# A change to a kernel

A Trainium2 kernel in Tile. Each change is traced through the code before it is run; then its result is given, and at the end why.

## The inputs

From the reference program:

~~~python
D_MODEL = 1024
BATCH = 1
SEQ = 1024
DEPTH = 1
D_MIX = D_MODEL
RET_WIDTH = D_MIX // 4
SSM_WIDTH = D_MIX // 4
ATT_WIDTH = D_MIX // 2
RET_DK = 64
RET_DV = 64
RET_HEADS = RET_WIDTH // RET_DV
RET_CHUNK = 128
SSM_CPG = 16
SSM_GROUPS = SSM_WIDTH // SSM_CPG
SSM_STATE = 64
ATT_HEAD_DIM = 64
ATT_HEADS = ATT_WIDTH // ATT_HEAD_DIM
ATT_KV_HEADS = 2
ATT_GQ = ATT_HEADS // ATT_KV_HEADS
KV_WIDTH = ATT_KV_HEADS * ATT_HEAD_DIM
ATT_WINDOW = 128
ATT_BLOCK = 128
D_IN = 4 * RET_WIDTH + SSM_WIDTH + ATT_WIDTH + 2 * KV_WIDTH
N_EXPERTS = 16
EXPERT_FF = 2 * D_MODEL
EC_FACTOR = 2
DEEPNORM_ALPHA = (2.0 * DEPTH) ** 0.25
DEEPNORM_BETA = (8.0 * DEPTH) ** -0.25
LN_EPS = 1e-5
NEG_INF = -1e30
kernel_name = "hybrid_retention_s5_swa_ec_encoder"
~~~

The reference program's inputs, by name, type and shape:

~~~text
x: float32 [1, 1024, 1024]
ln_in_g: float32 [1024]
ln_in_b: float32 [1024]
w_in: float32 [1, 1024, 2048]
ret_theta: float32 [1, 2, 4]
ssm_lambda_re: float32 [1, 2, 16, 64]
ssm_lambda_im: float32 [1, 2, 16, 64]
ssm_log_step: float32 [1, 2, 16]
ssm_b_re: float32 [1, 16, 64, 16]
ssm_b_im: float32 [1, 16, 64, 16]
ssm_c_re: float32 [1, 2, 16, 16, 64]
ssm_c_im: float32 [1, 2, 16, 16, 64]
ssm_d: float32 [1, 256]
ssm_w_glu: float32 [1, 256, 256]
ssm_b_glu: float32 [1, 256]
attn_sink: float32 [1, 8]
w_out: float32 [1, 1024, 1024]
ln1_g: float32 [1, 1024]
ln1_b: float32 [1, 1024]
router_w: float32 [1, 1024, 16]
exp_w_gate: float32 [1, 16, 1024, 2048]
exp_w_up: float32 [1, 16, 1024, 2048]
exp_w_down: float32 [1, 16, 2048, 1024]
ln2_g: float32 [1, 1024]
ln2_b: float32 [1, 1024]
~~~

## The kernel

This version passes the check below. Parts that the changes do not touch are left out, as marked.

~~~python
from contextlib import ExitStack
import numpy as np
import concourse.bass as bass
import concourse.tile as tile
from concourse import mybir
from concourse.masks import make_identity
F32 = mybir.dt.float32
F32R = mybir.dt.float32r
I32 = mybir.dt.int32
U32 = mybir.dt.uint32
BF16 = mybir.dt.bfloat16
AF = mybir.ActivationFunctionType
OP = mybir.AluOpType
# ... lines 14 to 16 left out
P = 128
L = 1024
D = 1024
NT = L // P
KC = D // P
E = 16
# ... lines 23 to 29 left out
def bcast(ap, n):
    return bass.AP(tensor=ap.tensor, offset=ap.offset, ap=[[0, P], [1, n]])
# ... lines 32 to 35 left out
def split(K, hi, lo, src, scale=None, lo_eng=None):
    nc = K.nc
    eng = lo_eng or nc.vector
    if scale is None:
        nc.scalar.activation(hi, src, AF.Copy)
        eng.tensor_tensor(lo, src, hi.bitcast(F32), OP.subtract)
    else:
        nc.scalar.activation(hi, src, AF.Copy, scale=scale)
        eng.scalar_tensor_tensor(lo, src, scale, hi.bitcast(F32), op0=OP.mult, op1=OP.subtract)
# ... lines 45 to 49 left out
    return [x.rearrange("p (c f) -> p c f", c=per)[:, c % per, a:b] for x in units[c // per]]
def constants(K, I):
    nc, cp = K.nc, K.consts
    K.ident = cp.tile([P, P], F32, name="ident")
# ... lines 54 to 60 stand in the diff
class Plan:
    def __init__(self):
        self.items = []
    def at(self, place, fn):
        self.items.append((place, len(self.items), fn))
    def run(self):
        for _, _, fn in sorted(self.items, key=lambda x: x[:2]):
            fn()
class Box(dict):
    def put(self, name, fn):
        return lambda: self.__setitem__(name, fn())
# ... lines 72 to 80 stand in the diff
        self.u[i] = u[:, 0, :], u[:, 1, :]
    def low(self, i):
        hi, lo = self.u[i]
        self.K.nc.vector.tensor_tensor(lo, self.raw[:, i, :], hi.bitcast(F32), OP.subtract)
def token_slice(t):
    half, i = divmod(t, NT // 2)
    return half, slice(i * P, (i + 1) * P)
class Norm:
    def __init__(self, K, I, pool, t):
        self.K, self.I, self.pool, self.t = K, I, pool, t
    def load(self, held=False):
        if self.t > 1:
            self.x = self.pool.tile([P, D], F32, name="x", bufs=3)
        else:
            self.x = self.K.uT[:, self.t].rearrange("p a b -> p (a b)")
        if held:
            self.K.nc.vector.memset(self.x[:, 0:1], 0.0)
        n = 1 if self.t else 2
        for i in range(n):
# ... lines 100 to 133 stand in the diff
    def lows(self, c0=0, c1=KC):
        half, ts = token_slice(self.t)
# ... lines 136 to 142 stand in the diff
        self.K.nc.vector.scalar_tensor_tensor(self.x, self.x, self.mv[:, 0:1], self.K.g0, op0=OP.subtract, op1=OP.mult)
    def shift(self):
        self.K.nc.vector.scalar_tensor_tensor(self.x, self.x, self.rs[:, 1:2], self.K.b0, op0=OP.mult, op1=OP.add)
    def store(self):
        self.K.nc.sync.dma_start(self.K.h_dram[self.t], self.x)
    def turn(self, q):
        self.pt = getattr(self, "pt", {})
        pt = self.pt[q] = self.K.ptp.tile([P, 4, P], F32, name="tp")
        for c in range(4):
            self.K.nc.tensor.transpose(pt[:, c, :], self.x[:, (q * 4 + c) * P:(q * 4 + c + 1) * P], self.K.ident)
    def parts(self, q):
        K = self.K
        half, ts = token_slice(self.t)
        hi, lo = (K.hT[s][half][:, q * 4:q * 4 + 4, ts] for s in range(2))
        split(K, hi, lo, self.pt.pop(q))
class Project:
    def __init__(self, K, pool, W, t):
        self.K, self.pool, self.W, self.t = K, pool, W, t
    def part(self, c0, c1):
        K, (half, ts) = self.K, token_slice(self.t)
        if c0 == 0:
            self.ps = K.pmm.tile([P, 512], F32, name="mm")
        for c in range(c0, c1):
            w = self.W[c // 4].u[c // 2 % 2]
            b = [x.rearrange("p (c f) -> p c f", c=2)[:, c % 2, :] for x in w]
            mm3(K.nc, self.ps, [K.hT[s][half][:, c, ts] for s in range(2)], b, c == 0, c == KC - 1)
    def whole(self, x, c0, c1):
        if c0 == 0:
            self.ps = self.K.pmm.tile([P, 512], F32, name="mm")
        for c in range(c0, c1):
            b = self.W[c // 4].raw[:, c // 2 % 2, c % 2 * 512:c % 2 * 512 + 512]
            self.K.nc.tensor.matmul(self.ps, x[:, c, :], b, start=c == 0, stop=c == KC - 1)
    def rows(self):
        nc, pool = self.K.nc, self.pool
        self.kt = pool.tile([P, 4, 64], F32, name="ktok", bufs=2)
        nc.scalar.activation(self.kt.rearrange("p a b -> p (a b)"), self.ps[:, 0:256], AF.Copy, scale=0.125)
        self.kv = pool.tile([P, 2, 256], F32, name="kv", bufs=2)
        nc.scalar.activation(self.kv[:, 1, :], self.ps[:, 256:512], AF.Copy)
    def decayed(self):
        self.k2 = self.pool.tile([P, 4, 2, 64], F32, name="k2", bufs=2)
        for h in range(4):
            for a in range(2):
                self.K.nc.scalar.activation(self.k2[:, h, a, :], self.kt[:, h, :], AF.Copy,
                                            scale=self.K.w2[:, h, a:a + 1])
    def turn(self):
        self.pt = self.K.ptp.tile([P, 4, P], F32, name="tp")
# ... lines 189 to 195 left out
    def sums(self):
        self.pk = self.K.psm.tile([P, 4, 64], F32, name="sm")
        for h in range(4):
            self.K.nc.tensor.matmul(self.pk[:, h, :], self.k2[:, h, :, :].rearrange("p a b -> p (a b)"),
                                    self.kv[:, 1, h * 64:(h + 1) * 64], start=True, stop=True)
    def state(self):
        K, t = self.K, self.t
        pkf = self.pk.rearrange("p a b -> p (a b)")
        if t < NT - 1:
            K.nc.scalar.activation(K.S[0:64, t + 1, :], pkf[0:64, :], AF.Copy)
        if t > 0:
            K.nc.scalar.activation(K.S[64:P, t - 1, :], pkf[64:P, :], AF.Copy)
# ... lines 208 to 214 stand in the diff
    lgf = lg.rearrange("p a b -> p (a b)")
    col = cp.tile([P, 2], F32, name="col")
    nc.gpsimd.iota(col[:, 0:1], pattern=[[1, 1]], base=P - 1, channel_multiplier=-1,
                   allow_small_or_imprecise_dtypes=True)
    nc.gpsimd.iota(col[:, 1:2], pattern=[[1, 1]], base=0, channel_multiplier=1,
                   allow_small_or_imprecise_dtypes=True)
    y, s, s2, acc, r, mn, ab = (small[:, i, :] for i in range(1, 8))
    po = nc.gpsimd
    def size():
        nc.scalar.activation(ab, th, AF.Abs)
        nc.scalar.activation(y, ab, AF.Exp, scale=-1.0)
    ops = [size,
           lambda: nc.vector.tensor_scalar(r, y, 2.0, None, op0=OP.add),
           lambda: nc.vector.reciprocal(r, r),
           lambda: nc.vector.tensor_tensor(s, y, r, OP.mult),
           lambda: nc.vector.tensor_tensor(s2, s, s, OP.mult),
           lambda: po.tensor_scalar(acc, s2, 1.0 / 17, 1.0 / 15, op0=OP.mult, op1=OP.add)]
    for n in (13, 11, 9, 7, 5, 3, 1):
        ops.append(lambda: po.tensor_tensor(acc, acc, s2, OP.mult))
        ops.append(lambda n=n: po.tensor_scalar(acc, acc, 1.0 / n, None, op0=OP.add))
    ops += [lambda: po.tensor_tensor(acc, acc, s, OP.mult),
            lambda: po.tensor_scalar(mn, th, 0.0, None, op0=OP.min),
            lambda: po.tensor_scalar(acc, acc, -2.0, None, op0=OP.mult),
            lambda: po.tensor_tensor(lgf, acc, mn, OP.add)]
    ops += [lambda a=a: po.tensor_tensor(K.w2[:, :, a], lg[:, a, :], col[:, a:a + 1].to_broadcast([P, 4]), OP.mult)
            for a in range(2)]
    def decays():
# ... lines 242 to 248 stand in the diff
    nc.gpsimd.iota(it[:, 0, :], pattern=[[1, P]], base=0, channel_multiplier=-1, allow_small_or_imprecise_dtypes=True)
    nc.gpsimd.iota(it[0:64, 2, :], pattern=[[1, P]], base=1, channel_multiplier=0, allow_small_or_imprecise_dtypes=True)
    nc.gpsimd.iota(it[64:P, 2, :], pattern=[[-1, P]], base=P, channel_multiplier=0, allow_small_or_imprecise_dtypes=True)
    K.dmat = cp.tile([P, 4, P], F32, name="dmat")
    K.wq = cp.tile([P, 4, P], F32, name="wq")
    ops = [lambda: nc.vector.tensor_scalar(it[:, 1, :], it[:, 0, :], -1.0, 0.0, op0=OP.mult, op1=OP.max),
           lambda: nc.vector.tensor_scalar(it[:, 0, :], it[:, 0, :], 0.0, None, op0=OP.max)]
    for h in range(4):
        ops.append(lambda h=h: nc.vector.tensor_scalar(K.dmat[:, h, :], it[:, 1, :], lg[:, 1, h:h + 1], None, op0=OP.mult))
        ops.append(lambda h=h: nc.vector.scalar_tensor_tensor(K.dmat[:, h, :], it[:, 0, :], lg[:, 0, h:h + 1],
                                                              K.dmat[:, h, :], op0=OP.mult, op1=OP.add))
    for a in range(2):
        r = slice(a * 64, (a + 1) * 64)
        for h in range(4):
            ops.append(lambda r=r, a=a, h=h: nc.vector.tensor_scalar(K.wq[r, h, :], it[r, 2, :], lg[r, a, h:h + 1], None,
# ... lines 264 to 267 left out
    return ops, exps
def retention_state(K):
    nc, S, ops = K.nc, K.S, []
    def step(r, c, n):
        tmp = K.ret.tile([P, 4, 64], F32, name="stmp", bufs=2)
        nc.vector.tensor_tensor(tmp[r], S[r, c, :].rearrange("p (h e) -> p h e", h=4),
                                K.dec[r, :, None].to_broadcast([64, 4, 64]), OP.mult)
        nc.vector.tensor_tensor(S[r, n, :], S[r, n, :], tmp[r].rearrange("p a b -> p (a b)"), OP.add)
    for a in range(2):
        for i in range(1, NT - 1):
            c, n = (i, i + 1) if a == 0 else (NT - 1 - i, NT - 2 - i)
            ops.append(lambda r=slice(a * 64, (a + 1) * 64), c=c, n=n: step(r, c, n))
    return ops[0:NT - 2], ops[NT - 2:]
class Turned:
    def __init__(self, K, units, m, half):
        self.K, self.units, self.m, self.half = K, units, m, half
    def part(self, c0, c1):
        K = self.K
        if c0 == 0:
            self.ps = K.pmm.tile([P, 512], F32, name="mm")
        for c in range(c0, c1):
            mm3(K.nc, self.ps, cols([self.units.u[self.m]], c, KC, P, 0, P),
                [K.hT[s][self.half][:, c, :] for s in range(2)], c == 0, c == KC - 1)
def query_rows(K, p, m, half):
    K.nc.scalar.activation(K.QT[:, m, half * 512:(half + 1) * 512], p.ps, AF.Copy)
class Chunk:
    def __init__(self, K, t):
        self.K, self.t, self.ts = K, t, slice(t * P, (t + 1) * P)
    def load(self):
        self.kv = self.K.retB.tile([P, 2, 256], F32, name="kv", bufs=3)
        self.K.nc.sync.dma_start(self.kv, self.K.kv_dram[self.t])
    def gate_part(self, units, c0, c1):
        K, (half, ts) = self.K, token_slice(self.t)
# ... lines 301 to 309 left out
        K = self.K
# ... lines 311 to 314 left out
    def decays(self):
        self.K.nc.vector.tensor_tensor(self.q, self.q, self.K.wq, OP.mult)
    def scores(self):
        K = self.K
# ... lines 319 to 321 left out
            pS = K.pat.tile([P, 2, P], F32, name="at")
# ... lines 323 to 330 left out
        K, t = self.K, self.t
# ... lines 332 to 335 left out
    def stats(self):
        nc, pool = self.K.nc, self.K.retB
        st = pool.tile([P, 4, 6], F32, name="rst", bufs=2)
        self.mv = pool.tile([P, 4, 2], F32, name="rmv", bufs=2)
# ... lines 340 to 345 left out
        self.rs = pool.tile([P, 4], F32, name="rrs", bufs=2)
# ... lines 347 to 355 left out
        of = self.o.rearrange("p a b -> p (a b)")
        self.K.nc.vector.tensor_tensor(of, of, self.g, OP.mult)
    def turn(self):
        of = self.o.rearrange("p a b -> p (a b)")
        self.pt = self.K.ptp.tile([P, 4, P], F32, name="tp")
# ... lines 361 to 380 left out
class Params:
    def __init__(self, K, I, pool, work):
        self.K, self.pool, self.work = K, pool, work
# ... lines 384 to 386 left out
        for t, src in ((self.sm[:, 0:3], "ssm_lam"), (self.B, "ssm_b"), (self.C, "ssm_c")):
# ... lines 388 to 394 left out
        K.LT = K.s5small.tile([P, 2, 16, 16], F32, name="LT")
        K.A = K.s5small.tile([P, 2, 2, 2, 16], F32, name="A")
# ... lines 397 to 401 left out
    def angles(self):
        nc, ve, sm = self.K.nc, self.K.nc.vector, self.sm
        lr, li, ls = sm[:, 0], sm[:, 1], sm[:, 2]
        st, a, th, mag, n, r, ab, si, co = (sm[:, i] for i in range(3, 12))
# ... lines 406 to 409 left out
        ops = [size,
# ... lines 411 to 414 left out
        src = th
        for bits in (7, 11, 11, None):
# ... lines 417 to 424 left out
            src = r
# ... lines 426 to 433 left out
    def powers(self):
        ve, PA, sm = self.K.nc.vector, self.PA, self.sm
        mag, si, co = sm[:, 6], sm[:, 10], sm[:, 11]
        ops = [lambda: ve.tensor_tensor(PA[:, 0, :, 1], mag, co, OP.mult),
# ... lines 438 to 448 left out
    def jumps(self):
        K, ve = self.K, self.K.nc.vector
        LT = K.LT
        def pw(T, s):
            return [T[:, i, :, s] for i in range(2)]
        ops = []
# ... lines 455 to 466 left out
    def quotients(self):
# ... lines 468 to 471 left out
        T, M, A_, S_ = ve.tensor_tensor, OP.mult, OP.add, OP.subtract
        ops = [lambda: T(z, z, w_, OP.max),
# ... lines 474 to 496 left out
        K = self.K
# ... lines 498 to 514 left out
        pt = self.K.ptp.tile([P, 4, P], F32, name="tp")
# ... lines 516 to 521 left out
    def outputs(self, d, ri):
        K, ve, q = self.K, self.K.nc.vector, slice(d * 8, d * 8 + 8)
        T = self.PA if d == 0 else self.PD
# ... lines 525 to 534 left out
        K = self.K
# ... lines 536 to 546 left out
def s5_states_part(K, d, g2, q):
    pv = K.pat.tile([P, 4, P], F32, name="at")
# ... lines 549 to 552 left out
    for ri in range(2):
        src = pv[ri * 64:(ri + 1) * 64]
        dst = K.VS[g2 * 64:(g2 + 1) * 64, ri, :, d * 8 + q * 4:d * 8 + q * 4 + 4, :]
        src = (src if d == 0 else src[:, :, ::-1]).rearrange("p q (b r) -> p r q b", r=16)
# ... lines 557 to 587 left out
def s5_states_store(K, d, ri):
    nc = K.nc
    SO = K.ast.tile([P, 8, P], F32, name="SO", tag="k4", bufs=3)
    src = K.VS[:, ri, :, d * 8:d * 8 + 8, :].rearrange("p r q b -> p q b r")
# ... lines 592 to 597 left out
class Lags:
    def __init__(self, K, I):
        self.K, self.w = K, {}
        self.dd = K.ast.tile([16, 16], F32, name="dd")
        K.nc.sync.dma_start(self.dd, I["ssm_d"])
    def load(self, g2, d, q):
        K = self.K
        w = K.ast.tile([P, 4, 9, 16], F32, name="WO", tag="k4", bufs=3)
        K.nc.sync.dma_start(w.rearrange("p a b c -> p a (b c)"), K.wo_dram[d][g2][:, q * 4:q * 4 + 4])
        bx = K.ast.tile([P, 4, 16], F32, name="BX", tag="q2", bufs=3)
        K.nc.sync.dma_start(bx, K.bx_dram[d][g2][:, q * 4:q * 4 + 4])
        self.w[g2, d, q] = w, bx
    def part(self, g2, d, q):
        K, (w, bx) = self.K, self.w.pop((g2, d, q))
        self.pk = K.pat.tile([P, 4, P], F32, name="at")
# ... lines 613 to 616 left out
    def put(self, g2, d, q):
        K = self.K
        if d == 1 and q == 0:
            self.kc = K.raw.tile([P, 8, 15, 16], F32, name="KC", tag="wraw")[0:16]
        src = self.pk[0:16].rearrange("p g (n c) -> p g n c", c=16)
# ... lines 622 to 628 left out
        K, nc = self.K, self.K.nc
# ... lines 630 to 636 left out
class Output:
    def __init__(self, K, I):
        self.K, self.I, self.x, self.pg, self.pt, self.glu, self.py, self.yT = K, I, {}, {}, {}, {}, {}, None
    def space(self, pool):
        K, I, self.pool = self.K, self.I, pool
# ... lines 642 to 647 left out
        K, I = self.K, self.I
        K.nc.sync.dma_start(self.wg, I["ssm_w_glu"])
        K.nc.sync.dma_start(self.bg, I["ssm_b_glu"])
    def bias(self):
        self.K.nc.vector.tensor_scalar(self.hb, self.bg, 0.5, None, op0=OP.mult)
    def load(self, g2, q, pool, bufs):
        K, nc = self.K, self.K.nc
        gs = slice(q * 4, q * 4 + 4)
        xw = pool.tile([P, 2176], F32, name="MUW", tag="muw", bufs=bufs)
        x = xw[:, 0:1024].rearrange("p (a b) -> p a b", a=8)
        nc.sync.dma_start(x[:, 0:4], K.m_dram[g2][:, gs])
        nc.sync.dma_start(x[:, 4:8], K.u_dram[:, g2, gs])
        w = xw[:, 1024:2176].rearrange("p (d g c) -> p d g c", d=2, g=4)
        for d in range(2):
            nc.sync.dma_start(w[:, d], K.wo_dram[d][g2][:, gs])
        self.x[g2, q] = x, w
    def states(self, g2, q, pool, bufs):
        K, nc = self.K, self.K.nc
# ... lines 666 to 670 left out
        K = self.K
        x, w, z = self.x.pop((g2, q))
        py = self.py[g2, q] = K.pmm.tile([P, 4, P], F32, name="mm")
# ... lines 674 to 682 left out
        pt = self.K.ptp.tile([P, 4, P], F32, name="tp")
        for i in range(4):
            self.K.nc.tensor.transpose(pt[:, i, :], self.YG[:, q * 4 + i, m * P:(m + 1) * P], self.K.ident)
        self.pt[m, q] = pt
    def turned(self, m, q):
        if self.yT is None:
            self.yT = self.pool.tile([P, 2, 8, P], F32, name="yT", tag="muw", bufs=1)
        dst, pt = self.yT[:, m, q * 4:q * 4 + 4, :], self.pt.pop((m, q))
        if q:
            self.K.nc.vector.tensor_scalar(dst, pt, 0.5, None, op0=OP.mult)
        else:
            self.K.nc.scalar.activation(dst, pt, AF.Copy, scale=0.5)
# ... lines 695 to 700 left out
        K = self.K
        g = self.glu[m, q] = K.ast.tile([P, 4, P], F32, name="glu", tag="k4", bufs=3)
        K.nc.scalar.activation(g, self.pg.pop((m, q)), AF.Tanh, bias=self.hb[:, m:m + 1], scale=1.0)
    def mixed(self, m, q):
        K = self.K
# ... lines 706 to 723 left out
    pt = K.ptp.tile([P, 4, P], F32, name="tp")
# ... lines 725 to 730 left out
def attention_query(K, parts, u):
    qs, p = parts
    K.nc.vector.scalar_tensor_tensor(qs[:, 1], p.ps, K.qscale[:, u:u + 1], qs[:, 0].bitcast(F32), op0=OP.mult,
                                     op1=OP.subtract)
def attention_query_store(K, parts, u, half):
    qs = parts[0]
# ... lines 737 to 742 left out
class Matrix:
    def __init__(self, K, I):
        self.K, self.I, self.raw = K, I, {}
        K.WO = [], []
    def load(self, c):
        self.raw[c] = self.K.raw.tile([P, 2, 1024], F32, name="wraw")
        self.K.nc.sync.dma_start(self.raw[c], self.I["w_out"][:, c:c + 2, :])
    def high(self, c):
        K = self.K
        if c % 4 == 0:
            for s in range(2):
                K.WO[s].append(K.hy.tile([P, KC // 2, D], F32R, name=f"WO{s}", tag="hy"))
        K.nc.scalar.activation(K.WO[0][c // 4][:, c % 4, :], self.raw[c - c % 2][:, c % 2, :], AF.Copy)
    def low(self, c):
        K = self.K
        hi, lo = (K.WO[s][c // 4][:, c % 4, :] for s in range(2))
        K.nc.vector.tensor_tensor(lo, self.raw[c - c % 2][:, c % 2, :], hi.bitcast(F32), OP.subtract)
    def part(self, c):
        self.high(c)
        self.low(c)
class Rows:
    def __init__(self, K, I, pool):
# ... lines 765 to 773 stand in the diff
def awake(K, n):
    pt = K.ptp.tile([P, 4, P], F32, name="tp")
    for i in range(n):
        K.nc.tensor.transpose(pt[:, i % 4, :], K.ident, K.ident)
def front(K, I, pool, close):
    nc, F, X = K.nc, Plan(), Box()
    at = F.at
    def spread(place, step, fns):
        for i, fn in enumerate(fns):
            at(place + i * step, fn)
        return place + len(fns) * step
    def thirds(place, p, gap=2.05):
        for i, (c0, c1) in enumerate(((0, 3), (3, 6), (6, 8))):
            at(place + i * gap, lambda c0=c0, c1=c1: p.part(c0, c1))
    W = [Units(K, I["w_in"][i], s) for i, s in ((0, 0), (1, 1), (2, 0), (3, 1), (5, 0), (4, 1), (6, 0), (7, 0))]
    WK, WU, WQ, WA, WG, W6, W7 = W[0:2], W[2], W[3], W[4], W[5], W[6], W[7]
    X["c_work"], X["work"] = pool("s5work")
    X["c_s5a"], X["s5a"] = pool("s5a")
    K.uT = X["s5a"].tile([P, 2, 8, P], F32, name="uT")
    c_ln, ln = pool("ln_in", side="right")
# ... lines 794 to 809 stand in the diff
    norm[3].load()
# ... lines 811 to 824 stand in the diff
    at(8.7, lambda: WK[0].low(0))
    at(8.75, lambda: WK[0].low(1))
# ... lines 827 to 856 stand in the diff
    S0, T = 14.0, 7.5
    tables, exps = retention_tables(K)
    fill = par.angles() + par.powers() + par.quotients() + tables
    at(S0 + T * NT + 5.0, exps)
    slots = []
    for t in range(NT):
# ... lines 863 to 868 left out
        rest = (p.rows, p.decayed, p.turn, p.keys, p.sums, p.state)
        for gap, fn in zip((T + 0.05 if t > 1 else 6.95, T + (0.6 if t > 1 else 2.75), T + 2.0, T + 2.7, T + 5.3, T + 5.8) if t else REST0, rest):
            at(s + gap, fn)
        if t + 1 < NT:
            n = norm[t + 1]
            if t:
                if t > 1:
                    at(s + (0.0 if t > 2 else -0.6), n.gain)
                    at(s + (1.3 if t > 2 else -0.55), n.shift)
                at(s + 3.0, n.store)
                for gap, fn, q in zip((4.4, 4.9, 5.4, 5.7) if t > 1 else (6.25, 6.26, 6.27, 6.28),
                                      (n.turn, n.turn, n.parts, n.parts), (0, 1, 0, 1)):
                    at(s + gap, lambda fn=fn, q=q: fn(q))
        if t and t + 2 < NT:
            at(s + 2.6, norm[t + 2].stats)
        if t > 1 and t + 3 < NT:
            at(s + 6.0, norm[t + 3].load)
# ... lines 886 to 900 left out
    at(S0 + T * 5, WU.load)
    at(S0 + T * 6, WQ.load)
# ... lines 903 to 909 left out
        m, half = divmod(i, 2)
# ... lines 911 to 918 left out
        K.s5w = X["s5w"][1]
        K.win = [K.s5w.tile([P, 8, 2, 2, 64], F32, name=f"win{d}") for d in range(2)]
        K.U = K.s5w.tile([P, 2, 8, P], F32, name="U")
# ... lines 922 to 944 left out
        half, m = divmod(i, 2)
# ... lines 946 to 950 left out
        K.ast = X["ast"][1]
        X["s5v"] = pool("s5v")
        K.s5v = X["s5v"][1]
        K.VS = K.s5v.tile([P, 2, 16, 16, 8], F32, name="VS")
        K.qscale = K.ast.tile([P, 4], F32, name="qscale")
# ... lines 956 to 990 left out
        at(s, lambda k=k: lag().part(*k))
# ... lines 992 to 1061 left out
        K.KHL = [X["kv"][1].tile([P, 2, L], F32R, name=f"KHL{kv}") for kv in range(2)]
        K.AV = X["kv"][1].tile([P, NT, 2, 2, 64], F32R, name="AV")
        X["yo"] = pool("yo", side="right")
        K.YO = X["yo"][1].tile([P, 2, P, 8], F32, name="YO")
# ... lines 1066 to 1086 left out
    A = s
    K.Q = {}
    for i, place in enumerate((e2 + 1.1, where["o0"] + 1.7, where["K1"] + 3.0)):
        at(place, lambda i=i: attention_queries(K, i))
# ... lines 1091 to 1094 left out
        K.opy, K.y = X["opy"][1], {}
# ... lines 1096 to 1100 left out
        K.op, K.tk = X["op"][1], X["tk"][1]
        K.g1 = K.op.tile([P, D], F32, name="g1")
        K.b1 = K.op.tile([P, D], F32, name="b1")
# ... lines 1104 to 1111 left out
    def rows_done():
        close(X["yo"][0], X["kv"][0], K.c_hl0)
        X["hla"], X["xt"] = pool("hla", side="right", bufs=2), pool("xt", side="right")
        K.hla, K.xt = X["hla"][1], X["xt"][1]
        K.X.xF = K.xt.tile([P, KC, P], F32, name="xF", tag="xT0", bufs=2)
    def turns_done():
        close(*K.psums)
        K.psums = []
# ... lines 1120 to 1123 left out
        K.ptp, K.pmm = K.ptp2, K.pg
# ... lines 1125 to 1145 left out
    K.halves = {}
    for half in range(2):
# ... lines 1148 to 1151 left out
    for half in range(2):
# ... lines 1153 to 1158 left out
    K.Q[i] = K.ast.tile([P, 4, P], F32R, name="qs", tag="q2", bufs=3)
    K.nc.gpsimd.dma_start(K.Q[i], K.q_dram[c // 4][kv][:, :, c % 4])
def attention_space(K):
    t = [K.hl[0].tile([P, 2, 1024], F32, name="S", tag="whl", bufs=2).rearrange("p a b -> p (a b)") for _ in range(2)]
    K.score = [t[i // 5][:, i % 5 * 3 * P:(i % 5 + 1) * 3 * P] for i in range(10)]
def attention_consts(K, I, cp):
    nc, K.small = K.nc, cp
    K.R = cp.tile([P, 3 * P], F32, name="R")
# ... lines 1167 to 1172 left out
    K.sink = cp.tile([P, 8], F32, name="sink")
# ... lines 1174 to 1181 left out
    ps = K.at[i, g] = K.pat.tile([P, 512], F32, name="at")
    for s in range(2):
        K.nc.tensor.matmul(ps[:, :W], K.Q[i][:, g, :], KHL[:, s, k0:k0 + W], start=s == 0, stop=s == 1)
def attention_max(K, i, g):
    c, b0, _, W = attention_span(i)
    if g == 0:
        K.P[i] = [], K.small.tile([P, 5, 4], F32, name="asm", bufs=4)
    S, sm = K.P[i]
# ... lines 1190 to 1201 left out
    W, (S, sm) = attention_span(i)[3], K.P[i]
    K.nc.scalar.activation(S[g][:, :W], S[g][:, :W], AF.Exp, bias=sm[:, 1, g:g + 1], accum_out=sm[:, 2, g:g + 1])
def attention_sum(K, i):
    _, _, rs, es, rd = (K.P[i][1][:, k] for k in range(5))
# ... lines 1206 to 1208 left out
    W, (S, sm) = attention_span(i)[3], K.P[i]
    K.nc.scalar.activation(S[g][:, :W], S[g][:, :W], AF.Copy, scale=sm[:, 4, g:g + 1])
def attention_turn(K, i, b):
    b0, S = attention_span(i)[1], K.P[i][0]
    pt = K.pt[i, b] = K.ptp.tile([P, 4, P], F32, name="tp")
# ... lines 1214 to 1216 left out
    K.pT[i, b] = K.ast.tile([P, 2, 512], F32R, name="pT", tag="k4", bufs=3)
# ... lines 1218 to 1224 left out
        K.av[i] = K.po.tile([P, 512], F32, name="po")
# ... lines 1226 to 1229 left out
def attention_rows(K, i, part):
# ... lines 1231 to 1235 left out
    elif part == 1:
        nc.vector.tensor_tensor(yl, hi, yh.bitcast(F32), OP.subtract)
# ... lines 1238 to 1240 left out
    K.y[t] = K.opy.tile([P, 2, P], F32, name="y", bufs=2)
    K.nc.sync.dma_start(K.y[t], K.y_dram[t])
def out_proj_load(K, t):
    z = K.Y.setdefault(t, [None] * 3)[2] = K.op.tile([P, D], F32, name="z", bufs=3)
    K.nc.sync.dma_start(z, K.h_dram[t])
def out_proj_split(K, t, j, low):
    Y = K.Y.setdefault(t, [None] * 3)
    if j == low == 0:
        for s in range(2):
            Y[s] = K.opy.tile([P, KC, P], F32R, name=("yh", "yl")[s], bufs=2)
    src = K.YO[:, :, t * 16:(t + 1) * 16, :].rearrange("p m k i -> p m (k i)") if j else K.y[t]
    hi, lo = (y[:, 2 * j:2 * j + 2, :] for y in Y[:2])
    if low:
        K.nc.vector.tensor_tensor(lo, src, hi.bitcast(F32), OP.subtract)
    else:
        K.nc.scalar.activation(hi, src, AF.Copy)
def out_proj_part(K, t, n, c0=0, c1=KC):
    yh, yl, _ = K.Y[t]
    if c0 == 0:
        K.ps[t, n] = K.pmm.tile([P, 512], F32, name="mm")
    for c in range(c0, c1):
        mm3(K.nc, K.ps[t, n], (yh[:, c], yl[:, c]), [K.WO[s][c // 4][:, c % 4, n * 512:(n + 1) * 512] for s in range(2)],
            c == 0, c == KC - 1)
def out_proj_sum(K, t, n):
    z = K.Y[t][2][:, n * 512:(n + 1) * 512]
    K.nc.vector.scalar_tensor_tensor(z, z, ALPHA, K.ps.pop((t, n)), op0=OP.mult, op1=OP.add)
def out_proj_half(K, t, n):
    if t not in K.st:
        K.st[t] = K.op.tile([P, 2, 6], F32, name="l1st", bufs=3)
    K.nc.vector.bn_stats(K.st[t][:, n, :], K.Y[t][2][:, n * 512:(n + 1) * 512])
def out_proj_stats(K, t):
    nc, pool = K.nc, K.op
    mv = pool.tile([P, 2], F32, name="l1mv", bufs=3)
    nc.vector.bn_aggr(mv, K.st.pop(t).rearrange("p a b -> p (a b)"))
    rs = pool.tile([P, 2], F32, name="l1rs", bufs=3)
    nc.vector.tensor_scalar(rs[:, 0:1], mv[:, 1:2], EPS, None, op0=OP.add)
    K.mr[t] = mv[:, 0:1], rs
def out_proj_power(K, t):
# ... lines 1279 to 1292 stand in the diff
    for i in range(2):
        K.nc.gpsimd.tensor_tensor(K.rw[:, i], rw, gb[:, i, :, None].to_broadcast([P, KC, E]), OP.mult)
def router_weights(K):
    ps = K.psm.tile([P, 2, E], F32, name="sm")
    for c in range(KC):
        K.nc.tensor.matmul(ps, K.ones, K.rw[:, :, c, :], start=(c == 0), stop=(c == KC - 1))
# ... lines 1299 to 1301 left out
    pt = K.rpt[q] = K.ptp.tile([P, 4, P], F32, name="tp")
    for c in range(4):
        K.nc.tensor.transpose(pt[:, c, :], z[:, (q * 4 + c) * P:(q * 4 + c + 1) * P], K.ident)
def router_copy(K, t, q):
    if q == 0:
        K.rt = K.op.tile([P, KC, P], F32, name="rt")
    rt, pt = K.rt[:, q * 4:q * 4 + 4, :], K.rpt[q]
    K.nc.scalar.activation(rt, pt, AF.Copy)
def router_part(K, t, q):
    if q == 0:
        K.pr[t] = K.psm.tile([P, E], F32, name="sm")
    for c in range(q * 4, q * 4 + 4):
        K.nc.tensor.matmul(K.pr[t], K.rt[:, c, :], K.rw[:, 0, c, :], start=(c == 0), stop=(c == KC - 1))
def router_logits(K, t):
    nc, pool = K.nc, K.op
    mean, rs = K.mr[t]
    nl = pool.tile([P, 2, E], F32, name="nl", bufs=2)
    nc.vector.scalar_tensor_tensor(nl[:, 0], K.rsum[:, 0], mean, K.pr.pop(t), op0=OP.mult, op1=OP.subtract)
    nc.vector.scalar_tensor_tensor(nl[:, 1], nl[:, 0], rs, K.rsum[:, 1], op0=OP.mult, op1=OP.subtract)
# ... lines 1321 to 1323 left out
    K.soft[t] = nl, s, a
def router_exp(K, t):
    nl, s, a = K.soft[t]
    K.nc.scalar.activation(a, nl[:, 1], AF.Exp, scale=-1.0, bias=s[:, 0:1], accum_out=s[:, 1:2])
def router_shares(K, t):
    _, s, a = K.soft.pop(t)
    K.nc.vector.reciprocal(s[:, 2:3], s[:, 1:2])
    K.nc.vector.tensor_scalar(K.aff[:, t, :], a, s[:, 2:3], None, op0=OP.mult)
def out_proj_columns(K, t, half):
    cs = slice(0, D) if half is None else slice(half * 512, (half + 1) * 512)
    return K.Y[t][2][:, cs], cs
def out_proj_gain(K, t, half=None):
    z, cs = out_proj_columns(K, t, half)
    K.nc.vector.scalar_tensor_tensor(z, z, K.mr[t][0], K.g1[:, cs], op0=OP.subtract, op1=OP.mult)
def out_proj_shift(K, t, half=None):
# ... lines 1339 to 1344 left out
    K.ah[t] = K.op.tile([P, D], F32, name="ah", tag="z" if late else "rt", bufs=3 if late else 1)
    K.nc.scalar.activation(K.ah[t], K.Y[t][2], AF.Copy, scale=ALPHA)
# ... lines 1347 to 1482 left out
    def at(c, kind, *idx, fn):
        ends = ENDS.get(kind, {}).get(c)
        place = PLACES[kind] if ends is None else ends
        for k in idx:
            place = place[k]
        F.at(zero + (max(PERIOD * c + place, -19.7) if ends is None else place), fn)
# ... lines 1489 to 1564 left out
def top_k_consts(K):
    nc, cp = K.nc, K.consts
    K.order01 = cp.tile([P, 2, P], BF16, name="order01")
# ... lines 1568 to 1570 left out
    K.slots = cp.tile([P, P], F32, name="slots")
    nc.gpsimd.iota(K.slots, pattern=[[1, P]], base=-L, channel_multiplier=0, allow_small_or_imprecise_dtypes=True)
    K.aff = cp.tile([P, NT, E], F32, name="aff")
    K.tok = cp.tile([P, NT, E, 5], BF16, name="tok")
# ... lines 1575 to 1578 left out
    K.rw = cp.tile([P, 2, KC, E], F32, name="rwg")
    K.slot = K.rw[:, 1]
# ... lines 1581 to 1587 left out
LT = NT - 1
def rank_consts(K):
    nc, tk = K.nc, K.tk
    K.rows = tk.tile([P, LT * P], F32, name="rows")
    K.cnt = tk.tile([P, NT, 8], F32, name="cnt")
# ... lines 1593 to 1596 left out
    K.upto = tk.tile([P, P], F32, name="upto")
    nc.gpsimd.memset(K.upto, -1.0)
    nc.gpsimd.affine_select(K.upto, K.upto, pattern=[[1, P]], base=0, channel_multiplier=-1,
                            compare_op=OP.is_ge, fill=0.0)
# ... lines 1601 to 1688 left out
def first_turned(K, half, i):
    if i == 0:
        K.halves[half] = K.ptp.tile([P, 4, P], F32, name="tp")
    src = (K.Y[LT][2], K.xc)[i]
# ... lines 1693 to 1797 left out
def turned(K, src, c0, space=None):
    pool, name = space or (K.ptp, "tp")
    pt = pool.tile([P, 4, P], F32, name=name)
    for c in range(4):
        K.nc.tensor.transpose(pt[:, c, :], src[:, (c0 + c) * P:(c0 + c + 1) * P], K.ident)
    return pt
# ... lines 1804 to 1821 left out
class Experts:
# ... lines 1823 to 1841 left out
    def load(self, i):
        if i < len(self.parted):
            k = self.parted[i]
            self.raw[k] = self.K.next_raw(i)
            self.K.nc.sync.dma_start(self.raw[k], self.order[k])
# ... lines 1847 to 1859 left out
    def low(self, k):
        while self.lows <= min(k, len(self.order) - 1):
# ... lines 1862 to 1864 left out
            u, raw = self.whl[k1], self.raw.pop(k1).rearrange("p a b -> p (a b)")
# ... lines 1866 to 1869 left out
    def at(self, when, q, s, fn):
        when.setdefault((q, s), []).append(fn)
# ... lines 1872 to 1974 left out
def final_consts(K, I):
    nc = K.nc
    gb = K.raw0.tile([P, 2, D], F32, name="gb2", tag="wraw")
# ... lines 1978 to 1986 left out
def write_out(K, ins, after):
    for st in after:
        K.tc.add_manual_dep(ins.ins, st.ins.name,
# ... lines 1990 to 2004 left out
def final_norm(X, t, q):
    K, b = X.K, {}
    def load():
        zz = K.raw0.tile([P, 2, D], F32, name="zz", tag="wraw")
        b["z"], b["y"], b["s"] = zz[:, 0, :], zz[:, 1, :], stats_tile(K)
        K.nc.sync.dma_start(b["z"], K.acc_dram[t * P:(t + 1) * P, :])
# ... lines 2011 to 2049 left out
def last_rows(X, e):
    K, nc, z = X.K, X.K.nc, X.K.last
    y = K.raw0.tile([P, 2, D], F32, name="yl", tag="wraw")[:, 0, :]
    st = K.ex.tile([P, 2, 6], F32, name="l2st")
    mv = K.ex.tile([P, 2], F32, name="l2mv")
    rs = K.ex.tile([P, 4], F32, name="l2rs")
# ... lines 2056 to 2066 left out
def build(tc, nc, I, O):
# ... lines 2068 to 2110 left out
    K.S = K.ret.tile([P, NT, 256], F32, name="S")
# ... lines 2112 to 2119 left out
    T = mybir.EngineType
# ... lines 2121 to 2124 left out
    K.next_raw = lambda k: (K.raw if k < 4 or (k - 4) % 5 > 2 else K.raw2).tile([P, 2, 1024], F32, name="wraw")
# ... lines 2126 to 2132 left out
    for half in range(2):
        X.tokens(0, half, X.xF[:, half * 4:half * 4 + 4, :])
    for i in range(4, 6):
        X.load(i)
    expert_gather(K, 0, K.numbers)
    X.load(6)
# ... lines 2139 to 2152 left out
def layout(inputs):
    a = {k: np.asarray(v) for k, v in inputs.items()}
    A = {"x": a["x"][0]}
    for k in ("ln_in_g", "ln_in_b", "ln2_g", "ln2_b"):
        A[k] = a[k].reshape(-1)
    for k in ("ln1_g", "ln1_b", "attn_sink", "ret_theta"):
        A[k] = a[k][0].reshape(-1)
    w = a["w_in"][0].reshape(KC, P, 2048).transpose(1, 0, 2)
    kv = w[:, :, 256:768]
    u = [kv[:, 0:4].reshape(P, 2, 1024), kv[:, 4:8].reshape(P, 2, 1024)]
    def wide(c0):
        return w[:, :, c0:c0 + 256].reshape(P, 2, 1024)
    def narrow(c0):
        return w[:, :, c0:c0 + 256].reshape(P, KC, 2, P).transpose(0, 2, 1, 3).reshape(P, 2, 1024)
    u += [narrow(1024), narrow(0), wide(768), narrow(1792), narrow(1280), narrow(1536)]
    A["w_in"] = np.stack(u)
    wo = a["w_out"][0]
    att = wo[512:].reshape(2, 4, 64, D).transpose(1, 0, 2, 3).reshape(512, D)
# ... lines 2171 to 2177 stand in the diff
        return v.reshape((P, 16) + v.shape[4:])
    step = np.broadcast_to(a["ssm_log_step"][0][..., None], (2, 16, 64))
    A["ssm_lam"] = np.stack([rows(a["ssm_lambda_re"][0]), rows(a["ssm_lambda_im"][0]), rows(step)], axis=1)
    A["ssm_c"] = np.stack([rows(a[k][0].transpose(0, 1, 3, 2)) for k in ("ssm_c_re", "ssm_c_im")], axis=1)
    A["ssm_b"] = np.stack([a[k][0].reshape(8, 2, 64, 16).transpose(1, 2, 0, 3).reshape(P, 8, 16)
                           for k in ("ssm_b_re", "ssm_b_im")], axis=1)
    A["ssm_d"] = a["ssm_d"][0].reshape(16, 16).T
    A["ssm_w_glu"] = a["ssm_w_glu"][0].reshape(2, P, 256).transpose(1, 0, 2)
    A["ssm_b_glu"] = a["ssm_b_glu"][0].reshape(2, P).T
    for k in ("exp_w_gate", "exp_w_up"):
        v = a[k][0].reshape(E, 2, 2, 2, P, 4, 512)
        A[k] = v.transpose(0, 5, 1, 4, 2, 3, 6).reshape(E, 4, 2, P, 2, 1024)
    v = a["exp_w_down"][0].reshape(E, 4, 2, 2, P, D)
    A["exp_w_down"] = v.transpose(0, 1, 2, 4, 3, 5)
    return {k: np.ascontiguousarray(v) for k, v in A.items()}
def kernel(**inputs):
# ... lines 2194 to 2196 left out
    A = layout(inputs)
    I = {k: nc.dram_tensor(f"in_{k}", v.shape, mybir.dt.from_np(v.dtype), kind="ExternalInput").ap()
         for k, v in A.items()}
    O = {"out": nc.dram_tensor("out", (L, D), F32, kind="ExternalOutput").ap()}
    with tile.TileContext(nc, schedule_with_timeline_sim=True) as tc:
        build(tc, nc, I, O)
    r = run_bass_kernel_spmd(nc, [{f"in_{k}": v for k, v in A.items()}], core_ids=[0])
    return r.results[0]["out"].reshape(1, L, D)
~~~

## The check

Each version is built for the chip and then run in the instruction-level simulator with its race detector on. The run must end, and the outputs must be finite and agree with the reference within bounds. A version can fail by a data race, a semaphore race, a deadlock, NaN or inf, wrong values, a read of memory that it has not written, or a refusal by the build. The simulator fills memory that was never written with NaN and refuses most reads of bytes that still belong to an earlier tile. Tile gives a tile its slot at its first write; tiles of one tag take their slots in the order in which the code first writes them, while other ready work may be reordered; a deadlock over slots is found when the kernel is built. The race detector takes semaphore waits and drains, with what follows from them, as order. Queue order serves between TensorE's matmuls and transposes, except in the row-tile case below; on another engine it does not order a compute instruction's write after an earlier compute instruction's read, whatever the distance. It also counts as data races, when nothing orders them, two engines on one PSUM bank and 32-partition quadrant, reads included; two matmuls from different row tiles of one tiling mode into one bank and quadrant; and two Pool instructions in which different Q7 cores both read or both write the same 16 partitions, the cores being counted from each operand's start partition. A wait on an engine's compute instruction covers its earlier compute instructions. Most reads of SBUF or PSUM bytes last written under another tensor's name are refused, padding included.

## Change 1, to the kernel above

~~~diff
--- before.py
+++ after.py
@@ -54,7 +54,7 @@
     make_identity(nc, K.ident)
     K.mhalf = cp.tile([P, 4], F32, name="mhalf")
     nc.gpsimd.memset(K.mhalf, -0.5)
-AWAKE = 16
+AWAKE = 12
 ROWS0 = 28.0, 35.8
 REST0 = -3.7, -3.6, 9.95, 10.0, 13.85, 13.9
 SPLIT0 = 39.0, 46.5
@@ -72,9 +72,11 @@
 class Units:
     def __init__(self, K, src, side):
         self.K, self.src, self.side, self.u = K, src, side, [None, None]
-    def load(self):
+    def load(self, parts=1):
         self.raw = self.K.raw.tile([P, 2, 1024], F32, name="wraw")
-        self.K.nc.sync.dma_start(self.raw, self.src)
+        for i in range(parts):
+            r = slice(i * 2 // parts, (i + 1) * 2 // parts)
+            self.K.nc.sync.dma_start(self.raw[:, r], self.src[:, r])
     def high(self, i):
         u = self.K.hl[self.side].tile([P, 2, 1024], F32R, name="whl", tag="whl", bufs=2)
         self.K.nc.scalar.activation(u[:, 0, :], self.raw[:, i, :], AF.Copy)
@@ -100,34 +102,27 @@
             cs = slice(i * D // n, (i + 1) * D // n)
             self.K.nc.sync.dma_start(self.x[:, cs], self.I["x"][self.t * P:(self.t + 1) * P, cs])
     def stats(self):
-        self.sums(0)
-        self.sums(1)
-        self.factors()
-    def sums(self, s):
-        if s == 0:
-            self.st = self.pool.tile([P, 2, 6], F32, name="l0st", bufs=3)
-        self.K.nc.vector.bn_stats(self.st[:, s, :], self.x[:, s * 512:(s + 1) * 512])
-    def factors(self):
-        nc, pool, st = self.K.nc, self.pool, self.st
+        nc, pool = self.K.nc, self.pool
+        st = pool.tile([P, 2, 6], F32, name="l0st", bufs=3)
+        for s in range(2):
+            nc.vector.bn_stats(st[:, s, :], self.x[:, s * 512:(s + 1) * 512])
         self.mv = pool.tile([P, 2], F32, name="l0mv", bufs=3)
         nc.vector.bn_aggr(self.mv, st.rearrange("p a b -> p (a b)"))
         self.rs = pool.tile([P, 2], F32, name="l0rs", bufs=3)
         nc.vector.tensor_scalar(self.rs[:, 0:1], self.mv[:, 1:2], EPS, None, op0=OP.add)
         nc.gpsimd.tensor_tensor(self.rs[:, 1:2], self.rs[:, 0:1], self.K.mhalf[:, 0:1], OP.pow)
-    def center(self, c0=0, c1=D):
-        x = self.x[:, c0:c1]
-        self.K.nc.vector.tensor_scalar(x, x, self.mv[:, 0:1], self.rs[:, 1:2], op0=OP.subtract, op1=OP.mult)
-    def affine(self, q, aside=False):
+    def center(self):
+        for half in range(2):
+            x = self.x[:, half * 512:(half + 1) * 512]
+            self.K.nc.vector.tensor_scalar(x, x, self.mv[:, 0:1], self.rs[:, 1:2], op0=OP.subtract, op1=OP.mult)
+    def affine(self, q):
         K, pt = self.K, self.pt.pop(q)
         if q == 0:
             self.xF = K.QT[:, self.t, :].rearrange("p (c f) -> p c f", c=KC)
         for i in range(4):
             c = q * 4 + i
             g, b = (K.gb0[:, j, c:c + 1] for j in range(2))
-            if aside:
-                K.nc.vector.tensor_scalar(self.xF[:, c, :], pt[:, i, :], g, b, op0=OP.mult, op1=OP.add)
-            else:
-                K.nc.scalar.activation(self.xF[:, c, :], pt[:, i, :], AF.Identity, bias=b, scale=g)
+            K.nc.scalar.activation(self.xF[:, c, :], pt[:, i, :], AF.Identity, bias=b, scale=g)
     def highs(self, c0=0, c1=KC):
         half, ts = token_slice(self.t)
         self.K.nc.scalar.activation(self.K.hT[0][half][:, c0:c1, ts], self.xF[:, c0:c1], AF.Copy)
@@ -136,7 +131,7 @@
         self.K.nc.vector.tensor_tensor(self.K.hT[1][half][:, c0:c1, ts], self.xF[:, c0:c1],
                                        self.K.hT[0][half][:, c0:c1, ts].bitcast(F32), OP.subtract)
     def back(self, q):
-        self.pt[q] = turned(self.K, self.xF.rearrange("p c f -> p (c f)"), q * 4, None if self.t else (self.K.pat, "at"))
+        self.pt[q] = turned(self.K, self.xF.rearrange("p c f -> p (c f)"), q * 4, (self.K.pat, "at"))
     def back_put(self, q):
         self.K.nc.scalar.activation(self.x[:, q * 512:(q + 1) * 512], self.pt.pop(q).rearrange("p a b -> p (a b)"), AF.Copy)
     def gain(self):
@@ -208,7 +203,7 @@
 def retention_consts(K, I):
     nc, cp = K.nc, K.ret
     small = cp.tile([P, 12, 8], F32, name="rsmall")
-    th = small[:, 0, :]
+    th = K.theta
     K.lg = lg = cp.tile([P, 2, 4], F32, name="lg")
     K.w2 = cp.tile([P, 4, 2], F32, name="w2")
     K.dec = cp.tile([P, 4], F32, name="dec")
@@ -242,7 +237,7 @@
         nc.scalar.activation(K.w2, K.w2, AF.Exp)
         for a in range(2):
             nc.scalar.activation(K.dec[a * 64:(a + 1) * 64, :], lg[a * 64:(a + 1) * 64, a, :], AF.Exp, scale=float(P))
-    return ops, decays, lambda: nc.sync.dma_start(th, bcast(I["ret_theta"], 8))
+    return ops, decays
 def retention_tables(K):
     nc, cp, lg = K.nc, K.ret, K.lg
     it = cp.tile([P, 3, P], F32, name="itmp")
@@ -765,9 +760,6 @@
         self.K, self.I = K, I
         K.g0 = pool.tile([P, D], F32, name="gb")
         K.b0 = pool.tile([P, D], F32, name="bb")
-        K.gb0 = pool.tile([P, 2, KC], F32, name="gbc")
-    def load_columns(self):
-        self.K.nc.sync.dma_start(self.K.gb0, self.I["ln_in_gb"])
     def load(self):
         self.K.nc.sync.dma_start(self.K.g0, bcast(self.I["ln_in_g"], D))
         self.K.nc.sync.dma_start(self.K.b0, bcast(self.I["ln_in_b"], D))
@@ -794,16 +786,14 @@
     norm = [Norm(K, I, ln, t) for t in range(NT)]
     proj = [Project(K, ln, WK, t) for t in range(NT)]
     rows = Rows(K, I, ln)
-    router_load(K, I)
+    norm[0].load()
+    small_load(K, I)
+    ops, decays = retention_consts(K, I)
+    WK[0].load(2)
     router_scale(K)
-    ops, decays, theta = retention_consts(K, I)
-    norm[0].load()
-    rows.load_columns()
-    WK[0].load()
-    theta()
     norm[0].stats()
     norm[1].load(held=True)
-    WK[1].load()
+    WK[1].load(2)
     norm[2].load()
     rows.load()
     par = Params(K, I, X["s5a"], X["work"])
@@ -811,14 +801,14 @@
     norm[4].load()
     at(2.0, lambda: awake(K, AWAKE))
     at(2.1, lambda: router_weights(K))
-    at(7.0, lambda: norm[0].center(0, 512))
-    at(7.01, lambda: norm[0].center(512, D))
-    spread(7.1, 0.001, ops[0:14])
+    at(2.2, ops[0])
+    at(7.0, norm[0].center)
+    spread(7.1, 0.001, ops[1:14])
     at(8.0, lambda: norm[0].turn(0))
     at(8.1, lambda: norm[0].turn(1))
     at(8.2, lambda: norm[0].affine(0))
+    at(8.25, lambda: norm[0].affine(1))
     at(8.3, lambda: WK[0].high(0))
-    at(8.4, lambda: norm[0].affine(1, aside=True))
     at(8.45, lambda: WK[0].high(1))
     at(8.5, norm[1].stats)
     at(8.6, norm[1].center)
@@ -827,30 +817,31 @@
     spread(8.8, 0.001, ops[14:])
     at(9.0, lambda: proj[0].whole(norm[0].xF, 0, 4))
     at(9.2, lambda: proj[0].whole(norm[0].xF, 4, 5))
+    at(9.25, lambda: norm[0].back(0))
     at(9.3, lambda: norm[1].turn(0))
     at(9.31, lambda: norm[1].turn(1))
     at(9.4, lambda: proj[0].whole(norm[0].xF, 5, 8))
-    at(9.42, lambda: norm[2].sums(0))
-    at(9.525, lambda: norm[2].sums(1))
-    at(9.526, norm[2].factors)
+    at(9.41, lambda: norm[0].back(1))
     at(9.5, lambda: norm[1].affine(0))
     at(9.51, lambda: norm[1].highs(0, 4))
     at(9.52, lambda: norm[1].lows(0, 4))
+    at(9.525, norm[2].stats)
     at(9.53, lambda: WK[1].high(0))
     at(9.54, lambda: WK[1].low(0))
-    at(9.55, norm[2].gain)
     at(9.56, lambda: norm[1].affine(1))
     at(9.6, lambda: norm[1].highs(4, 8))
     at(9.61, lambda: norm[1].lows(4, 8))
     at(9.65, lambda: WK[1].high(1))
     at(9.7, lambda: WK[1].low(1))
+    at(9.71, norm[2].gain)
     at(9.72, norm[2].shift)
     at(9.75, par.start)
     at(10.0, decays)
     for n, w in enumerate(ROWS0):
         for q in range(2):
-            at(w + 0.1 * q if n else (9.25, 9.41)[q], lambda n=n, q=q: norm[n].back(q))
-            at(w + 0.1 * q + 0.15, lambda n=n, q=q: norm[n].back_put(q))
+            if n:
+                at(27.72 + 0.01 * q, lambda n=n, q=q: norm[n].back(q))
+            at(w + 0.1 * q + 0.15 if n else 10.35 + 0.01 * q, lambda n=n, q=q: norm[n].back_put(q))
         at(w + 0.7, norm[n].store)
     at(SPLIT0[0], norm[0].highs)
     at(SPLIT0[1], norm[0].lows)
@@ -1279,14 +1270,14 @@
     mean, rs = K.mr[t]
     K.nc.gpsimd.tensor_tensor(rs[:, 1:2], rs[:, 0:1], K.mhalf[:, 0:1], OP.pow)
     K.mr[t] = mean, rs[:, 1:2]
-def router_load(K, I):
+def small_load(K, I):
     nc = K.nc
-    rw = K.S[:, 3, 0:P].rearrange("p (c e) -> p c e", c=KC)
-    gb = K.S[:, 4, 0:2 * KC].rearrange("p (i c) -> p i c", i=2)
-    K.ones = K.S[:, 3, P:2 * P]
-    nc.scalar.dma_start(rw, I["router_w"])
-    nc.scalar.dma_start(gb, I["ln1_gb"])
+    small, K.ones = K.S[:, 3, 0:168], K.S[:, 4, 0:P]
+    nc.scalar.dma_start(small, I["small"])
     nc.gpsimd.memset(K.ones, 1.0)
+    rw = small[:, 0:P].rearrange("p (c e) -> p c e", c=KC)
+    gb, K.gb0 = (small[:, P + 16 * i:P + 16 * i + 16].rearrange("p (i c) -> p i c", i=2) for i in range(2))
+    K.theta = small[:, 160:168]
     K.router = rw, gb
 def router_scale(K):
     rw, gb = K.router
@@ -2171,7 +2162,9 @@
     A["w_out"] = np.concatenate([wo[:512], att]).reshape(KC, P, D).transpose(1, 0, 2)
     A["ln_in_gb"] = np.stack([a[k].reshape(KC, P).T for k in ("ln_in_g", "ln_in_b")], axis=1)
     A["ln1_gb"] = np.stack([a[k][0].reshape(KC, P).T for k in ("ln1_g", "ln1_b")], axis=1)
-    A["router_w"] = a["router_w"][0].reshape(KC, P, E).transpose(1, 0, 2)
+    A["small"] = np.concatenate([a["router_w"][0].reshape(KC, P, E).transpose(1, 0, 2).reshape(P, KC * E),
+                                 A.pop("ln1_gb").reshape(P, 16), A.pop("ln_in_gb").reshape(P, 16),
+                                 np.broadcast_to(A.pop("ret_theta"), (P, 8))], axis=1)
     def rows(v):
         v = v.reshape((2, 8, 2, 64) + v.shape[3:])
         v = np.moveaxis(v, (2, 3), (0, 1))
~~~

### Trace

1. The hunks, in order.
   - `AWAKE` goes from 16 to 12: the number of transposes into one "tp" tile.
   - `Units.load(parts=1)` may split the load of a `wraw` tile [P, 2, 1024] over dim 1.
   - `Norm.stats` folds in `sums` and `factors` (tag "l0st"). `center` loses its column arguments, and `affine` loses `aside`.
   - `back` always uses `K.pat`, "at", where t=1 used "tp".
   - `retention_consts` takes `th = K.theta` and returns two values.
   - `Rows` loses the `gbc` tile and `load_columns`.
   - The prologue of `front` is reordered, with `small_load` in place of `router_load`, and both WK loads are split in two.
   - Places move: `ops[0]` to 2.2, `affine(1)` of norm 0 to 8.25, norm 2 `stats` to 9.525 and `gain` to 9.71, norm 0 `back_put` to 10.35 and 10.36, norm 1 `back` to 27.72 and 27.73.
   - `small_load` puts 168 columns in `K.S[:, 3]` and the ones in `K.S[:, 4, 0:P]`.
   - `layout` packs "small" and pops three arrays.

2. Awake. `pt[:, i % 4, :]` with n=12 runs i=0..11, so each of the four columns blocks is written three times. All are TensorE writes of one shape at one tile position, and queue order serves there. No printed line reads that tile. Closed.

3. The split load. For parts=2, i=0 gives slice(0, 1) and i=1 gives slice(1, 2). For parts=1, i=0 gives slice(0, 2). Both sides are [P, 1, 1024] in the split case, because `I["w_in"][i]` is [P, 2, 1024]. `high(0)` reads `raw[:, 0]` and `high(1)` reads `raw[:, 1]`, each fully written. `WU.load` and `WQ.load` are called without an argument and keep one DMA. The tile is made once per call, so the tag order WK0, WK1 stands.

4. The packed array. `router_w` reshapes to (P, 8·16) = 128 columns. `ln1_gb` is (P, 2, 8), giving 16; `ln_in_gb` gives 16; theta gives 8. The sum is 168, the width of `K.S[:, 3, 0:168]`, and a row of `K.S` has 256 columns. Do the views match? `gb` for i=0 is columns 128:144, which is `ln1_gb`; `K.gb0` for i=1 is 144:160, which is `ln_in_gb`; `small[:, 160:168]` is theta. The view "p (i c)" with i=2 has g and b outermost, as `np.stack(..., axis=1)` made them. `A["ret_theta"]` is flat with 8 elements, as the old `bcast(I["ret_theta"], 8)` shows, and broadcasts to (P, 8). The three pops come after their assignments. The printed uses of the three old inputs are all removed. Closed on values.

5. Who writes these names before the first read? `small_load` sets `K.theta` before `retention_consts` reads it as `th`, and `K.gb0` before any `affine`. `K.router` is set before `router_scale`. `ops, decays = retention_consts(K, I)` matches the two returned values. `K.S` is made in `build`; the old loader already wrote into it at this point. The old `small[:, 0, :]` is now unused, since the other work slices start at index 1.

6. Is anything in `K.S` overwritten too early? `state` writes `K.S[0:64, t + 1, :]` and `K.S[64:P, t - 1, :]`. Trip t=0 writes column block 1 low. Trip t=1 writes block 2 low and block 0 high. Trip t=2 writes block 3 low and block 1 high, the first touch of the packed data. Trip t=3 writes block 4 low, the first touch of the ones; t=4 completes block 3, and t=7 writes only block 6 high.
   The readers come first in the code: `ones` at 2.1; theta at 2.2 and in the `mn` operation of `ops[14:]` from 8.8; `gb0` at 8.2, 8.25, 9.5 and 9.56; `rw` and `gb` in the prologue. Norms with t > 1 use `g0` and `b0`, not `gb0`. `state` of t=2 lies past S0 = 14. Every packed value is dead by then.

7. Is the overwrite ordered on the engines? The reads of `gb0` as `bias` and `scale` are ScalarE reads, and the write by `state` is also ScalarE, where queue order does not order a write after a read. The chain is: `decayed` of t=2 on ScalarE comes later than the affines and writes `k2`; the matmuls of `sums` wait on it, and that wait covers earlier ScalarE instructions; `state` waits on those matmuls. The Pool reads of `rw`, `gb` and theta are tracked through the same tile `K.S`, and Tile puts waits on write-after-read. The same tracking orders the PE read of `ones`. No race.

8. The Pool instructions. `memset` of `K.ones` starts at partition 0, as do `router_scale` and the `po` operations, so the same core serves the same 16 partitions. The DMA writes block 3 and the memset block 4, which are disjoint. All of `ones` is written before the matmul reads it.

9. Norm 0 in place order. `center` at 7.0 writes both halves, the turns at 8.0 and 8.1 read them, and the affines at 8.2 and 8.25 pop `pt[0]` and `pt[1]`. `back(0)` at 9.25 and `back(1)` at 9.41 set them again, reading `xF`, complete after 8.25. `back_put` at 10.35 and 10.36 pops them and writes `x`, whose last reader was `turn(1)`. `store` stays at 28.7. Could `K.uT[:, 0]` be rewritten between 10.36 and 28.7? Its other role is the u projection, and `WU.load` is at 51.5. No printed line writes it in between.

10. Norm 1. The affines are at 9.5 and 9.56, `back` at 27.72 and 27.73, `back_put` at 35.95 and 36.05, and `store` at 36.5. `xF` lives in `K.QT[:, 1, :]`; `query_rows` needs the WQ weights, loaded at 59. Each `pt` key is set once and popped once.
    Do two "at" tiles held from 27.72 to 36.05 make a cycle? Norm 0 held two such tiles from 9.41 to 28.15 in the passing code and now frees them at 10.36, before norm 1 writes its own. `back_put` waits only on its own transposes and on old accesses to `x`, never on a later "at" tile. A later "at" writer could at most be delayed. The size of `pat` is in lines left out, but no cycle follows from the printed ones.

11. Norm 2. `stats` at 9.525, `gain` at 9.71 and `shift` at 9.72 keep their order, and `mv` and `rs` exist by then. The first turn is at the t=1 trip, later. `center` is called without arguments at both sites, and no printed call passes `aside` or uses `factors`. `Project.sums` is a different method.

12. Retention operations. `ops[0]` at 2.2 writes `ab` and `y`, `ops[1:14]` start at 7.1 and `ops[14:]` at 8.8. Each operation runs once and in its old order. Operand kinds are unchanged: ScalarE and Pool read SBUF views, and no Pool operand is in PSUM.

13. Weighing. No fault was met. The riskiest access is `K.gb0` and `K.theta` inside `K.S[:, 3]`, which `state` overwrites from t=2; it closes because all readers are placed by 9.56 and the `k2` to `sums` to `state` chain orders the overwrite. The remaining doubt is a use of a removed name in lines left out, and other "at" users near 27.72. The forecast is a pass.

Verdict before the run: it passes the check (chance of passing: 92 in 100).

### Result

The version passed the check.

## Why change 1 passed

A near version deadlocked:

~~~text
DeadlockException: Deadlock detected!
Tile at_448 (needed by I-449, InstMatmult from kernel.py::1793) is waiting for a slot of tag 'at' (without tag= or offset=, a tile's tag is its name) of pool 'pat' (bufs=2); all of that tag's slots are held by at_334, at_352.
If the tiles on a line above must be live at the same time, raise bufs= for their tag or give some of them another tag.
  line 2194, in kernel: with tile.TileContext(nc, schedule_with_timeline_sim=True) as tc:
~~~

From that version to this one:

~~~diff
--- before.py
+++ after.py
@@ -842,5 +842,5 @@
             if n:
                 at(27.72 + 0.01 * q, lambda n=n, q=q: norm[n].back(q))
-            at(w + 0.1 * q + 0.15, lambda n=n, q=q: norm[n].back_put(q))
+            at(w + 0.1 * q + 0.15 if n else 10.35 + 0.01 * q, lambda n=n, q=q: norm[n].back_put(q))
         at(w + 0.7, norm[n].store)
     at(SPLIT0[0], norm[0].highs)
~~~

The easiest place to break was the two-slot tag "at" of pool `pat`. Norm 0's `back(0)` and `back(1)`, at 9.25 and 9.41, fill both slots through `turned`. The change also sends norm 1's `back` to "at", at 27.72 and 27.73. What keeps it right is `if n else 10.35 + 0.01 * q`: norm 0's `back_put`, the reader of its two tiles, is written at 10.35 and 10.36, before norm 1's first write.

The near version differs only there. Its norm 0 `back_put` stood at 28.0 + 0.15 = 28.15 and at 28.25, after 27.72. The message has `at_448` waiting for a slot held by `at_334` and `at_352`. These are likely norm 1's first tile and norm 0's two, since `back` is the only printed caller that hands `turned` the `pat` space. That the late readers could not be taken ahead of the waiting transpose is what the message shows; the exact blocking chain is not printed.

The earlier kernel also kept norm 0's reads at 28.15 and 28.25. There norm 1's `back` wrote "tp" tiles, and only at 35.8 and 35.9, after those reads; either difference kept it from needing a third "at" slot while norm 0 held two. The rule, from the message with bufs=2: a third tile of the tag needs one holder released. The place numbers come from the code.

On a chip. No chip run of this version is shown, and a pass in the simulator leaves that open.

The trace in hindsight. Step 10 decided it: norm 0 "now frees them at 10.36, before norm 1 writes its own".

Two statements there are false. "A later "at" writer could at most be delayed": with only norm 0's reads moved back to 28.15 and 28.25, the build ended in a deadlock on "at". "Each `pt` key is set once and popped once": for norm 1, `turn` and `back` each set a key, and `affine` and `back_put` each pop it, so twice.

Step 10 also rested on the size of `pat`, which is left out; the message gives 2. Step 13 ranked `K.S` as riskiest and left other "at" users and removed names in unseen lines open; the pass settles both for the simulator.

To carry over. When a change moves a tile's first write to another tag or to an earlier place, list that tag's live tiles at the new place and check that the readers of enough of them are written before it; do not assume that the scheduler will pull later readers forward.
